# A change to a kernel

A Trainium2 kernel in Tile. Each change is traced through the code before it is run; then its result is given, and at the end why.

## The inputs

From the reference program:

~~~python
D_MODEL = 2048
BATCH = 1
SEQ = 256
DEPTH = 2
N_META = 16
BLOCK = 128
FRONT_PAD = (-N_META) % BLOCK
N_A_LAYERS = DEPTH // 2
N_B_LAYERS = DEPTH - N_A_LAYERS
RWKV_HEAD = 64
RWKV_HEADS = D_MODEL // RWKV_HEAD
LORA_DECAY = 96
LORA_ICLR = 96
LORA_VRES = 64
LORA_GATE = 256
SB_HEAD = 128
SB_HEADS = D_MODEL // SB_HEAD
D_FF = -(-8 * D_MODEL // (3 * 256)) * 256
RMS_EPS = 1e-6
GN_EPS = 64e-5
kernel_name = 'hybrid_rwkv7_stickbreaking_yoco'
_drawn_inputs = setup_inputs
def setup_inputs(seed: int = 0) -> dict:
    key = jax.random.key(seed)
    ks = iter(jax.random.split(key, 48))
    f32 = jnp.float32
    def nrm(shape, scale):
        return jax.random.normal(next(ks), shape, f32) * scale
    def unif(shape, lo, hi):
        return jax.random.uniform(next(ks), shape, f32, lo, hi)
    D, F, NA, NB = D_MODEL, D_FF, N_A_LAYERS, N_B_LAYERS
    d_in = D ** -0.5
    d_out = D ** -0.5 * (2 * DEPTH) ** -0.5
    return {
        'x': nrm((BATCH, SEQ, D), 1.0),
        'meta_tokens': nrm((N_META, D), 1.0),
        'mix_norm_g': 1.0 + nrm((DEPTH, D), 0.02),
        'ffn_norm_g': 1.0 + nrm((DEPTH, D), 0.02),
        'ffn_w_gate': nrm((DEPTH, D, F), d_in),
        'ffn_w_up': nrm((DEPTH, D, F), d_in),
        'ffn_w_down': nrm((DEPTH, F, D), F ** -0.5 * (2 * DEPTH) ** -0.5),
        'rwkv_mu': unif((NA, 6, D), 0.0, 1.0),
        'rwkv_w_r': nrm((NA, D, D), d_in),
        'rwkv_w_k': nrm((NA, D, D), d_in),
        'rwkv_w_v': nrm((NA, D, D), d_in),
        'rwkv_w_o': nrm((NA, D, D), d_out),
        'rwkv_dec_w0': unif((NA, D), -6.0, -1.0),
        'rwkv_dec_w1': nrm((NA, D, LORA_DECAY), d_in),
        'rwkv_dec_w2': nrm((NA, LORA_DECAY, D), 0.1 * LORA_DECAY ** -0.5),
        'rwkv_a_w0': nrm((NA, D), 0.1),
        'rwkv_a_w1': nrm((NA, D, LORA_ICLR), d_in),
        'rwkv_a_w2': nrm((NA, LORA_ICLR, D), 0.1 * LORA_ICLR ** -0.5),
        'rwkv_g_w1': nrm((NA, D, LORA_GATE), d_in),
        'rwkv_g_w2': nrm((NA, LORA_GATE, D), LORA_GATE ** -0.5),
        'rwkv_k_k': 0.85 + nrm((NA, D), 0.02),
        'rwkv_k_a': 1.0 + nrm((NA, D), 0.02),
        'rwkv_r_k': nrm((NA, RWKV_HEADS, RWKV_HEAD), 0.1),
        'rwkv_gn_w': 1.0 + nrm((NA, D), 0.02),
        'rwkv_gn_b': nrm((NA, D), 0.02),
        'rwkv_v_w0': 1.0 + nrm((NA - 1, D), 0.1),
        'rwkv_v_w1': nrm((NA - 1, D, LORA_VRES), d_in),
        'rwkv_v_w2': nrm((NA - 1, LORA_VRES, D), 0.1 * LORA_VRES ** -0.5),
        'kv_norm_g': 1.0 + nrm((D,), 0.02),
        'sb_w_k': nrm((D, D), d_in),
        'sb_w_v': nrm((D, D), d_in),
        'sb_k_gain': 1.0 + nrm((SB_HEAD,), 0.02),
        'sb_w_q': nrm((NB, D, D), d_in),
        'sb_q_gain': 1.0 + nrm((NB, SB_HEAD), 0.02),
        'sb_w_o': nrm((NB, D, D), d_out),
    }
def setup_inputs(seed=0):
    import zlib
    import numpy as np
    out = dict(_drawn_inputs(seed))
    spreads = {}
    factors = {'mix_norm_g': 5.106,
     'ffn_norm_g': 40.744,
     'rwkv_dec_w1': 64.0,
     'rwkv_dec_w2': 64.0,
     'rwkv_a_w0': 4.422,
     'rwkv_a_w1': 4.77,
     'rwkv_a_w2': 4.758,
     'rwkv_k_k': 200.0,
     'rwkv_k_a': 8.0,
     'rwkv_gn_w': 200.0,
     'rwkv_gn_b': 200.0,
     'kv_norm_g': 200.0,
     'sb_k_gain': 200.0,
     'sb_q_gain': 200.0,
     'rwkv_dec_w0': 3.689}
    for name, (base, spread) in spreads.items():
        noise = np.random.default_rng([zlib.crc32(name.encode()), seed]).standard_normal(out[name].shape)
        drawn = base * np.exp(spread * noise) if base else spread * noise
        out[name] = jnp.asarray(drawn.astype(out[name].dtype))
    for name, factor in factors.items():
        out[name] = (out[name] * factor).astype(out[name].dtype)
    return out
~~~

## The kernel

This version passes the check below. Parts that the changes do not touch are left out, as marked.

~~~python
import math
from contextlib import ExitStack, nullcontext
import numpy as np
import concourse.bacc as bacc
import concourse.bass as bass
import concourse.tile as tile
from concourse import mybir
from concourse.bass_utils import run_bass_kernel_spmd
F32 = mybir.dt.float32
F32R = mybir.dt.float32r
AF = mybir.ActivationFunctionType
ALU = mybir.AluOpType
# ... lines 13 to 22 left out
C = 64
# ... lines 24 to 54 left out
BUFS = {n: 2 for n in "BK AR0 G An Tt X AK BV0".split()}
# ... lines 56 to 115 left out
    def tile(self, *args, **kw):
        self.n ^= 1
        kw["tag"] = "b"
        return self.pools[1 - self.n].tile(*args, **kw)
class Builder:
# ... lines 121 to 181 left out
    def scaled(self, dst, out, rs):
        V, n = self.nc.vector, dst.shape[1]
# ... lines 184 to 188 left out
        V.tensor_tensor(dst, out[:, :n], c, ALU.add)
        V.tensor_tensor(dst, dst, rs, ALU.mult)
    def added(self, h, out):
        n = h.shape[1]
        for c in range(0, out.shape[1], n):
            self.nc.vector.tensor_tensor(h, h, out[:, c:c + n], ALU.add)
# ... lines 195 to 243 left out
    def build(self):
        tc, nc = self.tc, self.nc
        with ExitStack() as ctx:
# ... lines 247 to 252 left out
            self.rstd_p = ctx.enter_context(tc.tile_pool(name="rstd", bufs=1))
# ... lines 254 to 295 left out
    def vectors(self):
# ... lines 297 to 315 left out
        nc.vector.tensor_scalar(self.dv[:, 2 * NK:3 * NK], v16("k_a"), -1.0, 2.0,
                                ALU.mult, ALU.add)
# ... lines 318 to 320 left out
        nc.vector.tensor_scalar(self.dv[:, 3 * NK:9 * NK], self.vecs[:, 0:6 * NK], -1.0, 1.0,
                                ALU.mult, ALU.add)
# ... lines 323 to 328 left out
    def time_mix(self):
# ... lines 330 to 337 left out
        self.dram = self.hid_ctx.enter_context(
            tc.tile_pool(name="dr", bufs=2, space=bass.MemoryType.DRAM))
        self.l2 = self.hid_ctx.enter_context(
            tc.tile_pool(name="l2", bufs=2, reuse_waits="tile"))
# ... lines 342 to 344 left out
        with ExitStack() as ctx:
            sp = ctx.enter_context(tc.tile_pool(name="sp", bufs=1, reuse_waits="tile"))
            self.dq = nc.sync
            self.static = []
            self.s2 = []
            zero = sp.tile([128, 2, 2, 2, 64], F32, name="zero", tag="X", bufs=BUFS["X"])
            zero = zero.rearrange("p a b c t -> p (a b c t)")[:, :325]
            nc.gpsimd.memset(zero, 0.0)
            for i in range(2):
                st = {}
                for n, w in (("V0", 64),):
                    st[n] = sp.tile([128, w], F32, name=f"{n}_{i}", tag=f"{n}_{i}")
# ... lines 357 to 361 left out
                self.s2.append(z)
            self.blk = [sp.tile([128, 128], F32R, name="blk", tag=f"blk{i}") for i in range(2)]
            for t, n in zip(self.blk, ("blk", "blk64")):
                nc.scalar.copy(t, self.cst(n))
            self.P = sp.tile([128, 17 + 65 * NCH], F32, name="P", tag="P")
            nc.gpsimd.memset(self.P[:, 0:1], 1.0)
            nc.gpsimd.memset(self.P[:, 17:].rearrange("p (c t) -> p c t", t=65)[:, :, 0:1], 1.0)
            with tc.manual_schedule(engines={mybir.EngineType.PE, mybir.EngineType.SP}):
                self.scan(sp)
# ... lines 371 to 373 left out
    def prologue(self, hid):
        tc, nc, a = self.tc, self.nc, self.a
        V, A = nc.vector, nc.scalar
        with ExitStack() as ctx:
# ... lines 378 to 391 left out
            for k in range(0, NK, 2):
                sq = x0.tile([128, 2 * T], F32, name="sq", tag="hl")
                A.activation(sq, self.x2[k // 2], AF.Square)
                s2 = xtile()
                V.tensor_tensor(s2, sq[:, :T], sq[:, T:], ALU.add)
                nc.tensor.matmul(ss[:, :T], od, s2, start=k == 0, stop=k == NK - 2)
            for _ in range(NWARM):
                nc.tensor.matmul(warm[:, :T], od, s2, start=True, stop=True)
# ... lines 400 to 405 left out
            V.scalar_tensor_tensor(rn, ms, RMS_EPS, rn, ALU.add, ALU.mult)
            V.scalar_tensor_tensor(rn, rn, -3.0, r, ALU.add, ALU.mult)
            def mixed(i, k, out):
                u = pt.tile([128, T], F32, name="u", tag="u", bufs=NSQ)
                A.mul(u, hn[k][:, :T], self.vec(f"mu{i}", k))
                V.scalar_tensor_tensor(out, hn[k][:, 1:], self.vec(f"om{i}", k), u, ALU.mult, ALU.add)
# ... lines 412 to 451 left out
            def key_out(m, ps):
# ... lines 453 to 456 left out
                s2 = xtile() if m < NK - 1 else self.rstd_p.tile([128, T], F32, name="s2",
                                                                 tag="rstdt")
                A.activation(s2, kt, AF.Square, scale=self.vec("k_k", m))
                if m < NK - 1:
                    hs = pt.tile([128, 2 * T], F32R, name="hs", tag="hs", bufs=1)
                    A.copy(hs[:, :T], s2)
                    V.tensor_tensor(hs[:, T:], s2, hs[:, :T].bitcast(F32), ALU.subtract)
                    s2 = hs
                late.append((m, s2))
# ... lines 466 to 472 left out
            def head_sq(m, s2):
                o = 14 - 2 * (m % 8)
                out = kq[m // 8][:, :T]
                if m == NK - 1:
                    nc.tensor.matmul(out[:32], self.cst("sel")[:, o:o + 32], s2, start=False,
                                     stop=True, skip_group_check=True)
                    return
                for i in range(2):
                    nc.tensor.matmul(out, sel[:, o:o + 128], s2[:, i * T:i * T + T],
# ... lines 482 to 507 left out
            def rest():
# ... lines 509 to 541 left out
                        A.copy(t, bk[i, 0][:96, :T])
                        self.ha = hsplit(t, name)
                for j in range(2):
                    g = xtile()
                    A.activation(g, bk[5, j][:, :T], AF.Tanh, scale=0.5)
                    V.tensor_scalar(g, g, 0.5, 0.5, ALU.mult, ALU.add)
                    self.hg.append(hsplit(g, f"hg{j}"))
                yield 1
                for k in range(NK):
                    self.xr.append(mix(0, k, self.xs2))
                    yield 1
            g = rest()
            for m in range(G0, NK):
                key_out(m, self.proj(a["w_k"][m], xk))
                for _ in range(RSTEP):
                    next(g, 0)
            while next(g, 0):
                pass
            self.wx = None
    def interleave(self, make, stride, tail=None):
        gens = []
        tick = 0
        p = 0
        while gens or p < NK:
            if p == NK and tail:
                gens.append(tail)
                tail = None
            if p < NK and tick >= p * stride:
                gens.append(make(p))
                p += 1
            for g in list(gens):
                if next(g, 0) == 0:
                    gens.remove(g)
            tick += 1
    def rstd_of(self, ms):
        nc = self.nc
        r = self.rstd_p.tile([128, T], F32, name="rstd", tag="rstd")
        n = ms.shape[1]
        t = self.rstd_p.tile([128, T], F32, name="rstdt", tag="rstdt")
        nc.scalar.activation(r[:, :n], ms, AF.Ln, bias=self.eps)
        nc.scalar.activation(r[:, :n], r[:, :n], AF.Exp, scale=-0.5)
        self.newton(r[:, :n], ms, RMS_EPS, t[:, :n])
        return r[:, :n]
    def newton(self, r, x, eps, t):
        V = self.nc.vector
        V.tensor_tensor(t, r, r, ALU.mult)
        V.scalar_tensor_tensor(t, x, eps, t, ALU.add, ALU.mult)
        V.tensor_scalar(t, t, -0.5, 1.5, ALU.mult, ALU.add)
        V.tensor_tensor(r, r, t, ALU.mult)
    def scan(self, sp):
        self.sp = sp
        self.turn[1] = 0
        self.rot = (self.pfr, "fr"), (self.psc, "sc"), (self.psd, "sd")
        self.steady = False
        ring = sp.tile([128, 4096], F32, name="G", tag="G")
        self.G = ring[:, :5 * 512].rearrange("p (g h q r t) -> p g h q r t", g=5, h=2, q=2, r=2)
        self.ring = ring
        for i in range(2):
            self.nc.gpsimd.memset(ring[:, 3072 + i * 768:3328 + i * 768], 0.0)
        pairs = {p: Pair(self, p) for p in range(NK)}
        stream = self.stream(pairs)
        left = [0]
        next(stream)
        def fill(k):
            left[0] += k
            while left[0] >= 1:
                left[0] -= 1
                next(stream, 0)
        self.latest = self.outputs = self.hold = None
        self.load_low(None, pairs[0])
        for n in range(-3, NK):
            get = lambda i: pairs.get(n + i)
            A, M, B, C = get(0), get(1), get(2), get(3)
            if n == -1:
                fill(10)
            f = fill if C else lambda k: fill(k * DRAIN[n])
            self.steady = 0 <= n <= JOINED
            if self.steady:
                self.period(n, A, M, B, C, get(4), f)
                continue
# ... lines 622 to 628 stand in the diff
                A.start()
                A.states()
                A.step(1)
            elif B and not M:
                f(4)
            if B:
                B.chunk0()
                B.chunk0_out()
            if n >= NK - 2:
                fill(1)
            if A:
                A.step(2)
            if n >= NK - 2:
                fill(1)
            if B:
                B.scores(0)
# ... lines 645 to 651 stand in the diff
                fill(1)
            if A:
                A.step(4)
            if B:
                B.neg()
            if C:
                C.lora()
            if B:
                (f if C else fill)(1)
                B.bonus()
                B.tokens()
            if A:
                A.squares = A.parts(A.sq)
            f({-3: 8 + LEAD, -2: 3, -1: 9, NK - 3: 6, NK - 2: 10}.get(n, 8))
            if B and n + 2 == NK - 1:
                self.rot = self.rot[1:]
            if M:
                M.left(16)
            if A and M:
                A.deviation()
            elif A:
                A.norm()
            if n == -3:
                pop, head_sq, key_max, key_norm = self.late_keys
                head_sq(*pop())
                keys = key_max(1)
            elif n == -1:
                key_norm(1, keys)
            f(4)
            if B and not M:
                B.solve()
            if M:
                M.right(16)
            if A and M:
                A.normed(self.filled)
            if A:
                A.gate()
                A.gated()
            f(4)
            if M:
                M.left(32)
            if M and A and not B:
                for x in A.ended:
                    self.behind(x, M.cut)
            late = B and A
            if B and not late:
                B.values()
            if late:
                f(2)
                B.values()
            f(2 if late else 4)
            if M:
                if B and A:
                    self.turn[1] += 1
                M.right(32)
            self.load_low(M, get(4))
            f(4)
            if M:
                M.apply()
            f(4 if n != -1 else 2)
            if M and n >= 0:
                M.trans()
            f(4 if n not in (-1, NK - 2) else 2)
        fill(100)
    def period(self, n, A, M, B, C, D, f):
        M.inverse()
        self.split_low(A, C)
        marks = self.marks = [self.steps[-4]] if self.steps else []
        straight, across = B.score_jobs()
        if n > 0:
            zb = A.right_jobs(32)
            A.run(*zb[:2], *across[:2], *zb[2:6], *across[2:4], *zb[6:])
            A.right_sum()
        else:
            B.run(*across[:4])
        A.start()
        B.run(*straight[:2], *across[4:6], *straight[2:4], *across[6:])
        marks.append(B.mark)
        B.chunk0(A.cb)
        B.run(*straight[4:6])
        if n > 0:
            kv = M.value_jobs(A.zb[:, 256:])
# ... lines 734 to 739 left out
        if n > 0:
            M.valued()
# ... lines 742 to 753 left out
        if n > 0:
            M.left(16)
            marks.append(M.mark)
# ... lines 757 to 759 left out
            M.right(16)
            A.step(4)
            B.tokens(A.copied)
        else:
            B.turned()
            A.step(2)
            M.left(16)
# ... lines 767 to 769 left out
            M.right(16)
# ... lines 771 to 778 left out
        if n < JOINED:
            M.left(32, B.value0_jobs())
            B.valued0()
        else:
            M.left(32)
            B.values()
        f(4)
        self.load_low(M, D)
# ... lines 787 to 793 left out
        M.right(32)
# ... lines 795 to 798 left out
        M.apply()
        f(2)
        M.trans()
# ... lines 802 to 807 left out
    def load_low(self, A, C):
# ... lines 809 to 812 left out
        if C:
# ... lines 814 to 816 left out
            nc.sync.dma_start(C.rn, self.rkd[2 * p:2 * p + 2].unsqueeze(1).to_broadcast([2, 64, T]))
# ... lines 818 to 844 left out
    def rbank(self, name, after=None):
# ... lines 846 to 940 left out
    def finish_h(self, k, n0, first, gains):
# ... lines 942 to 948 left out
        else:
            nc.vector.tensor_tensor(self.sqacc[:, n0:], self.sqacc[:, n0:], sq[:, n0:], ALU.add)
# ... lines 951 to 956 left out
    def wo_first(self):
# ... lines 958 to 979 left out
        for m in range(nh + 1, NK):
            self.wo.append(self.proj(a["w_o"][m], self.o, late=m == nh + 1))
            for k in range(len(acts), min(m + 1, len(acts) + 2) if m < NK - 1 else NK):
                h = self.h[k]
                nc.vector.tensor_tensor(h, h, self.wo[k], ALU.add)
# ... lines 985 to 1026 left out
    def head_norm(self, x, n, gain, out):
# ... lines 1028 to 1042 left out
        nc.vector.scalar_tensor_tensor(t[:, :n], ms[:, :n], RMS_EPS, t[:, :n], ALU.add, ALU.mult)
        nc.vector.tensor_scalar(t[:, :n], t[:, :n], -0.5, 1.5, ALU.mult, ALU.add)
        nc.vector.scalar_tensor_tensor(y[:, :n], y[:, :n], gain, t[:, :n], ALU.mult, ALU.mult)
        nc.vector.tensor_tensor(out, x, y[:, :n], ALU.mult)
    def attention(self):
        tc, nc, a = self.tc, self.nc, self.a
        rs = self.rs
        with ExitStack() as ctx:
# ... lines 1051 to 1060 left out
            nc.vector.tensor_scalar(self.barred, self.cst("nmask"), -30000.0, -30000.0, ALU.mult, ALU.add)
# ... lines 1062 to 1096 left out
    def attn_head(self, m, K, Vv, rs, os):
        nc, a, at = self.nc, self.a, self.at
        PE, V, A = nc.tensor, nc.vector, nc.scalar
# ... lines 1100 to 1123 left out
        V.scalar_tensor_tensor(lk, z[:, :n], 0.0, e, ALU.max, ALU.add)
# ... lines 1125 to 1132 left out
        for lk in (lkh, lkl):
            PE.matmul(lt[:, :n], self.tri, lk, start=False, stop=False)
            PE.matmul(lt[:, 112:256], self.one128, lk[:, 256:400], start=False, stop=False)
            PE.matmul(two, self.one128, lk[:, 400:416].unsqueeze(1).to_broadcast([128, 2, 16]),
                      start=False, stop=lk is lkl)
        yield 1
        V.tensor_tensor(e, e, lt[:, :n], ALU.add)
# ... lines 1140 to 1153 left out
class Pair:
    def __init__(self, b, p):
        self.b, self.p, self.nc = b, p, b.nc
        self.V, self.A, self.PE = b.nc.vector, b.nc.scalar, b.nc.tensor
    def t272(self, name, n=T):
        tag = ALIAS.get(name, name)
        return self.b.sp.tile([128, n], F32, name=name, tag=tag, bufs=BUFS.get(tag, 1))
    def big(self, name, *shape):
        return self.b.sp.tile([128, *shape], F32, name=name, tag=name, bufs=BUFS.get(name, 1))
    def vec(self, name):
        return self.b.vec(name, self.p)
    def head_sums(self, name, block, x, after=None):
# ... lines 1166 to 1169 left out
    def parts(self, x):
        hs = self.b.sp.tile([128, 2 * T], F32R, name="hs", tag="hs")
# ... lines 1172 to 1174 left out
    def lora(self):
        b, p, V, A, nc = self.b, self.p, self.V, self.A, self.nc
# ... lines 1177 to 1186 left out
        V.tensor_scalar(ld, ld, 0.5 * DEC_C, 0.5 * DEC_C, ALU.mult, ALU.add)
        V.tensor_tensor_scan(L, b.cst("reset"), ld, 0.0, ALU.mult, ALU.add)
# ... lines 1189 to 1199 left out
        V.tensor_scalar(k2, ta, self.vec("k_a"), self.vec("oka"), ALU.mult, ALU.add)
# ... lines 1201 to 1217 left out
        V.scalar_tensor_tensor(AR0[:, 0:2], kk[:, :META].unsqueeze(1).to_broadcast([128, 2, META]),
                               -1.0, P[:, :META].unsqueeze(1).to_broadcast([128, 2, META]),
                               ALU.mult, ALU.mult)
        V.scalar_tensor_tensor(ARV[:, 1], kk[:, META:].rearrange("p (c t) -> p c t", t=C), -1.0,
                               Pc[:, :, :C], ALU.mult, ALU.mult)
        V.scalar_tensor_tensor(kk, ta, 1.0, kk, ALU.add, ALU.mult)
        V.tensor_tensor(self.B0[:, 0:META], kk[:, :META], Q[:, :META], ALU.mult)
        V.tensor_tensor(par(BK, 1, 0), c4(kk), c4(Q), ALU.mult)
        V.tensor_tensor(self.B0[:, 32:32 + META], k2[:, :META], Q[:, :META], ALU.mult)
        V.tensor_tensor(par(BK, 0, 1), c4(k2), c4(Q), ALU.mult)
    def after_v(self, vp):
        A = self.A
        A.copy(self.V0[:, 32:32 + META], vp[:, :META])
        A.copy(self.ARV[:, 2], vp[:, META:].rearrange("p (c t) -> p c t", t=C))
    def after_r(self, rp):
        V = self.V
        V.tensor_tensor(self.AR0[:, 2], rp[:, :META], self.P[:, 1:17], ALU.mult)
        r = V.tensor_tensor(self.ARV[:, 0], rp[:, META:].rearrange("p (c t) -> p c t", t=C),
                            self.Pc[:, :, 1:], ALU.mult)
        self.rk = self.t272("rs")
        rk = V.scalar_tensor_tensor(self.rk, rp, self.vec("hrk"), self.k2, ALU.mult, ALU.mult)
        self.rk = self.parts(self.rk)
        self.received = r, rk, self.rest
    def chunk0(self, cb=None):
        z0 = cb[:, T + 192:T + 240] if self.b.steady else self.b.rbank("z0")
        for h in HS:
            self.PE.matmul(z0[h, 0:48], self.B0[h], self.AR0[h].rearrange("p s t -> p (s t)"),
                           start=not self.b.steady, stop=True, skip_group_check=True)
        self.z0 = z0
        if not self.b.steady:
            self.chunk0_tokens((z0, z0))
    def chunk0_tokens(self, z0):
        PE, cst = self.PE, self.b.cst
        for z, h in zip(z0, HS):
            PE.matmul(z[h, 256:320], self.B0[h], cst("eye64")[h], start=True, stop=True)
        for z, h in zip(z0, HS):
            PE.matmul(z[h, 320:384], self.V0[h], cst("cen")[h, h], start=True, stop=True)
    def chunk0_out(self):
        cst, z0 = self.b.cst, self.z0
        self.V.tensor_tensor(self.pad[:, :192].rearrange("p (s x) -> p s x", s=3)[:, :, 0:META],
                             z0[:, 0:48].rearrange("p (s t) -> p s t", s=3),
                             cst("m_c0").rearrange("p (s t) -> p s t", s=3), ALU.mult)
        if not self.b.steady:
            self.BV0 = self.big("BV0", 128)
            self.A.copy(self.BV0, z0[:, 256:384])
    def score_jobs(self):
        b = self.b
        self.sb = [b.rbank("ba"), b.rbank("bb")]
        jobs = [], []
        for c in range(1, 5):
            for h in range(2):
                for s in range(2):
                    jobs[s != h].append((self.sb[h][HS[s], (c - 1) * 128:c * 128], self.BK[HS[h], c - 1, s],
                                         self.ARV[HS[h], 0:2, c - 1]))
        return jobs
    def scores(self, i, between=None):
        if i == 0:
            straight, across = self.score_jobs()
            self.sj = [x for j in range(0, 8, 2) for x in straight[j:j + 2] + across[j:j + 2]]
        self.run(*self.sj[8 * i:8 * i + 8])
        if i > 0:
            self.masks(between)
    def masks(self, between=None):
        b, p = self.b, self.p
        g0, g1 = p % 2, 2 + p % 3
        self.G0, self.G1 = b.G[:, g0], b.G[:, g1]
        self.G01 = b.G[:, g0:g1 + 1:g1 - g0]
        o1, o2 = g1 * 512, 2560 + p % 2 * 768
        five = b.ring[:, o2:o2 + 640].rearrange("p (a r t) -> p a r t", a=5, r=2)
        self.five = five
        self.G2 = five[:, :4].rearrange("p (h q) r t -> p h q r t", h=2)
        m2 = b.cst("mask2").rearrange("p (s t) -> p s t", s=2).unsqueeze(1).to_broadcast([128, 4, 2, 64])
        first = None
        for h in (1, 0):
            m = self.V.tensor_tensor(b.twice(o1 + h * 256, o2 + h * 256),
                                     self.sb[h].rearrange("p (x s t) -> p x s t", x=4, s=2), m2, ALU.mult)
            b.behind(m, first)
            first = m
        if not b.steady:
            self.blocks16(between)
    def blocks16(self, between=None):
        b = self.b
        s1 = b.dram.tile([10, 65, 64], F32, name="s1", tag="s1")
        for r in range(2):
# ... lines 1302 to 1309 stand in the diff
        return f[:, 0:1024].rearrange("n (i t) -> n i t", t=64)[:, :, 0:16]
    def neg(self):
        b = self.b
        b0 = [b.rbank("b00"), b.rbank("b01")]
        for c, h in ORDER:
            q, r = (c - 1) // 2, (c - 1) % 2
            self.PE.matmul(b0[h][HS[r], q * 64:(q + 1) * 64], self.ARV[HS[h], 1, c - 1],
                           self.BK[HS[h], c - 1, 1 - r], start=True, stop=True)
        self.An = An = self.big("An", 4, 64)
        if b.steady:
            self.chunk0_tokens(b0)
        for h in range(2):
            self.A.copy(An[:, h * 2:h * 2 + 2].rearrange("p c t -> p (c t)"), b0[h][:, :128])
        if b.steady:
            self.BV0 = self.big("BV0", 128)
            for h, r in enumerate(HS):
                self.A.copy(self.BV0[r], b0[h][r, 256:384])
    def bonus(self):
        bp = self.head_sums("bonus", self.b.blk[0], self.rk, 0)
        self.bv = self.t272("bv")
        self.V.tensor_tensor(self.bv[:, :META], self.V0[:, 32:32 + META], bp[:, :META], ALU.mult)
        c4 = lambda x: x[:, META:].rearrange("p (c t) -> p c t", t=C)
        self.b.last = self.V.tensor_tensor(c4(self.bv), self.ARV[:, 2], c4(bp), ALU.mult)
    def solve(self):
# ... lines 1334 to 1352 stand in the diff
        b = self.b
        self.Tt = self.big("Tt", 5, 64)
        for r in range(2):
            b.dq.dma_start(self.Tt[HS[r]], self.s2.rearrange("(a r) i t -> r i a t", r=2)[r, 0:64])
    def turned(self):
        b = self.b
        self.tb = tb = b.rbank("tb", 2)
        for r in range(2):
            for q in range(2):
                u = (r * 2 + q) * 128
                self.PE.transpose(tb[:, u:u + 128], self.BK[:, q * 2 + r].rearrange("p s t -> p (s t)"),
                                  b.cst("ident"))
    def tokens(self, after=None):
        b, PE, A = self.b, self.PE, self.A
        if not b.steady:
            self.turned()
        tb = self.tb
        tv = b.rbank("tv", 1)
        for q in range(2):
            PE.transpose(tv[:, q * 128:q * 128 + 128], self.ARV[:, 1, q * 2:q * 2 + 2].rearrange("p c t -> p (c t)"), b.cst("ident"))
        for q in range(2):
            PE.matmul(tv[:, 256 + q * 128:384 + q * 128], self.ARV[:, 2, q * 2:q * 2 + 2].rearrange("p c t -> p (c t)"), b.cst("cen"),
                      start=True, stop=True)
        for r in range(2):
            with b.tc.issue_after(after.ins) if after else nullcontext():
                A.copy(self.G0[:, :, :, r],
                       tb[:, r * 256:r * 256 + 256].rearrange("p (q h t) -> p h q t", q=2, h=2))
        self.AK = self.big("AK", 2, 2, 2, 64)
        A.copy(self.AK[:, :, 0], tv[:, :256].rearrange("p (q h t) -> p q h t", q=2, h=2))
        self.X = X = self.big("X", 2, 2, 2, 64)
        for r in range(2):
            A.copy(X[HS[r], r], tv[HS[r], 256:].rearrange("p (q h t) -> p q h t", q=2, h=2))
    def value_jobs(self, kv):
        self.kv = kv
        return [(kv[HS[r], (h * 2 + q) * 64:(h * 2 + q + 1) * 64], self.G2[HS[r], h, q, r], self.X[HS[r], r, q, h])
                for h in range(2) for q in range(2) for r in range(2)]
    def valued(self):
        self.A.copy(self.AK[:, :, 1], self.kv.rearrange("p (h q t) -> p q h t", q=2, h=2))
    def value0_jobs(self):
        self.k0 = k0 = self.b.rbank("k0")
        return [(k0[o, 0:64], self.SC0[h, 0:64], self.BV0[h, 64:128]) for h, o in PAIRS]
    def valued0(self):
        self.KV0 = self.big("KV0", 64)
        self.A.copy(self.KV0, self.k0[:, 0:64])
    def values(self):
        jobs = self.value_jobs(self.b.rbank("kv")[:, 0:256])
        self.run(*jobs, *self.value0_jobs())
        self.valued()
        self.valued0()
    def left(self, s, beside=()):
        b, V, PE = self.b, self.V, self.PE
        Tt, An = self.Tt, self.An
        flat = "p c t -> p (c t)"
        self.Tn = self.big("Tn", 4, 64)
        with b.tc.issue_after(b.last.ins):
            V.transpose(self.Tn.rearrange(flat), Tt[:, :4].rearrange(flat))
        yb = b.rbank(f"yb{s}")
        jobs = [(yb[r, i * 64:i * 64 + 64], An[r, i], Tt[r, i]) for i in range(4) for r in HS]
        self.run(*jobs[:2], *beside, *jobs[2:])
        wb = b.corner() if s == 16 else yb
        for h, o in PAIRS:
            w = (Tt[o, 4], self.KV0[o]) if s == 16 else (self.BV0[h, 0:64], self.WV0[h])
            self.mark = PE.matmul(wb[h, 256:320], *w, start=True, stop=True)
        self.Ys = self.big("Ys", 4, 64)
        self.cut = V.tensor_tensor(self.Ys, yb[:, :256].rearrange("p (c t) -> p c t", t=64),
                        b.cst(f"lv{s}").unsqueeze(1).to_broadcast([128, 4, 64]), ALU.mult)
        if s == 16:
            self.WV0 = self.big("WV0", 64)
            V.tensor_tensor(self.WV0, wb[:, 256:320], self.BV0[:, 64:128], ALU.add)
        else:
            self.S = self.big("S", 5, 64)
            self.A.activation(self.S[:, 1], yb[:, 256:320], AF.Copy, scale=self.pe[:, 0:1])
    def right_jobs(self, s):
        self.zb = zb = self.b.rbank(f"zb{s}")
        return [(zb[r, i * 64:i * 64 + 64], self.Tn[r, i], self.Ys[r, i]) for i in range(4) for r in HS]
    def right_sum(self):
        self.b.filled = self.V.tensor_tensor(self.Tt[:, :4], self.Tt[:, :4],
                             self.zb[:, :256].rearrange("p (c t) -> p c t", t=64), ALU.add)
    def right(self, s):
        self.run(*self.right_jobs(s))
# ... lines 1433 to 1448 left out
    def trans(self):
        b, V = self.b, self.V
# ... lines 1451 to 1457 left out
        for r in range(2):
            x = rm[r][:, :256].rearrange("p (q s t) -> p q s t", q=2, s=2)
            V.tensor_tensor(self.Mp.rearrange("p (q r) t -> p q r t", q=2)[:, :, r], x[:, :, 0],
                            b.cst("eye64").unsqueeze(1).to_broadcast([128, 2, 64]), ALU.add)
            b.last = V.tensor_tensor(self.Rh.rearrange("p (q r) t -> p q r t", q=2)[:, :, r], x[:, :, 1],
                            self.ARV[:, 0].rearrange("p (q r) t -> p q r t", q=2)[:, :, r], ALU.add)
# ... lines 1464 to 1507 left out
    def normed(self, after=None):
        V, y, sq, vb, rs2 = self.V, self.y, self.sq, self.vb, self.rs2
        self.b.behind(V.tensor_tensor(sq, rs2, rs2, ALU.mult), after)
        V.scalar_tensor_tensor(sq, vb, GN_EPS, sq, ALU.add, ALU.mult)
        V.scalar_tensor_tensor(rs2, sq, -3.0, rs2, ALU.add, ALU.mult)
        self.ended = [V.tensor_tensor(y, y, rs2, ALU.mult),
                      V.scalar_tensor_tensor(y, y, self.vec("mgn"), self.bv, ALU.mult, ALU.add)]
# ... lines 1515 to 1520 left out
    def gated(self, after=None):
        b = self.b
        o = b.kp.tile([128, T], F32, name="o", tag="kp")
        b.behind(self.V.scalar_tensor_tensor(o, self.y, self.vec("gn_b"), self.gp[:, :T], ALU.add, ALU.mult),
# ... lines 1525 to 1574 left out
~~~

## The check

Each version is built for the chip and then run in the instruction-level simulator with its race detector on. The run must end, and the outputs must be finite and agree with the reference within bounds. A version can fail by a data race, a semaphore race, a deadlock, NaN or inf, wrong values, a read of memory that it has not written, or a refusal by the build. The simulator fills memory that was never written with NaN and refuses most reads of bytes that still belong to an earlier tile. Tile gives a tile its slot at its first write; tiles of one tag take their slots in the order in which the code first writes them, while other ready work may be reordered; a deadlock over slots is found when the kernel is built. The race detector takes semaphore waits and drains, with what follows from them, as order. Queue order serves between TensorE's matmuls and transposes, except in the row-tile case below; on another engine it does not order a compute instruction's write after an earlier compute instruction's read, whatever the distance. It also counts as data races, when nothing orders them, two engines on one PSUM bank and 32-partition quadrant, reads included; two matmuls from different row tiles of one tiling mode into one bank and quadrant; and two Pool instructions in which different Q7 cores both read or both write the same 16 partitions, the cores being counted from each operand's start partition. A wait on an engine's compute instruction covers its earlier compute instructions. Most reads of SBUF or PSUM bytes last written under another tensor's name are refused, padding included.

## Change 1, to the kernel above

~~~diff
--- before.py
+++ after.py
@@ -622,7 +622,7 @@
             if n == NK - 1:
                 self.rot = self.rot[-1:]
             if M:
-                M.inverse(n != -1)
+                M.inverse()
             if A or C:
                 self.split_low(A, C)
             if A:
@@ -645,7 +645,7 @@
             if A:
                 A.step(3)
             if B:
-                B.scores(1, M.fetch if n == -1 else None)
+                B.scores(1)
                 if A or M:
                     B.solve()
             if n >= NK - 2:
@@ -1302,8 +1302,10 @@
             b.dq.dma_start(s1.rearrange("(a r) i t -> r i a t", r=2)[r, 0:64], self.five[HS[1 - r], :, r])
         if between:
             between()
-        self.As = b.sp.tile([40, 16, 16], F32, name="As", tag="As")
-        b.dq.dma_start(self.As, self.diag(s1))
+        self.As = b.sp.tile([80, 16, 16], F32, name="As", tag="As")
+        self.nc.gpsimd.memset(self.As[:, :, 15:16], 0.0)
+        for g in range(2):
+            b.dq.dma_start(self.As[40 * g:40 * g + 40, :16 - g, :16 - g], self.diag(s1)[:, g:, g:])
     @staticmethod
     def diag(t):
         f = t.rearrange("s i t -> (s i t)").rearrange("(n x) -> n x", x=16 * 65)
@@ -1334,19 +1336,20 @@
         if self.b.steady:
             self.blocks16()
         b, V, As = self.b, self.nc.gpsimd, self.As
-        Tm = b.sp.tile([40, 64], F32, name="Tm", tag="Tm")
+        Tm = b.sp.tile([80, 64], F32, name="Tm", tag="Tm")
         for i in range(1, 15):
-            n = 15 - i
-            t = Tm[:, :i * n].rearrange("p (i t) -> p i t", t=n)
-            V.tensor_tensor(t, As[:, 0:i, i:i + 1].to_broadcast([40, i, n]),
-                            As[:, i:i + 1, i + 1:].to_broadcast([40, i, n]), ALU.mult)
-            V.tensor_tensor(As[:, 0:i, i + 1:], As[:, 0:i, i + 1:], t, ALU.add)
+            n, m = 15 - i, (i + 1) // 2
+            t = Tm[:, :m * n].rearrange("p (i t) -> p i t", t=n)
+            x = V.tensor_tensor(t, As[:, 0:i:2, i:i + 1].to_broadcast([80, m, n]),
+                                As[:, i:i + 1, i + 1:].to_broadcast([80, m, n]), ALU.mult)
+            V.tensor_tensor(As[:, 0:i:2, i + 1:], As[:, 0:i:2, i + 1:], t, ALU.add)
             if i == 1:
                 V.memset(As.rearrange("p i t -> p (i t)")[:, ::17], 1.0)
     def inverse(self, fetched=True):
         b = self.b
         self.s2 = b.s2[self.p % 2]
-        b.dq.dma_start(self.diag(self.s2), self.As)
+        for g in range(2):
+            b.dq.dma_start(self.diag(self.s2)[:, g::2, g:], self.As[40 * g:40 * g + 40, 0::2, :16 - g])
         if fetched:
             self.fetch()
     def fetch(self):
~~~

### Trace

1. The hunks in order.
- Hunk 1: `M.inverse(n != -1)` becomes `M.inverse()`. At n = -1 `fetch` now runs inside `inverse`; it touches `s2` and tag `Tt` (2 slots).
- Hunk 2: `B.scores(1)` loses the `M.fetch` callback.
- Hunk 3: `As` grows from [40,16,16] to [80,16,16], gains a Pool memset of column 15, and is loaded by two DMAs from `diag(s1)`.
- Hunk 4: `Tm` grows to [80,64]; the solve loop updates rows `0:i:2` on 80 partitions.
- Hunk 5: `inverse` stores `As` to `diag(s2)` with two DMAs, one per row parity.

2. What `diag` gives. `s1` holds 10·65·64 = 41600 elements; 41600 / 1040 = 40 rows n. Element [n,i,t] lies at n·1040 + i·64 + t, with i, t < 16. Since 1040 = 16·64 + 16, these are the four 16×16 diagonal blocks of each of ten matrices. Shape [40,16,16].

3. Loads, hunk 3. g = 0: `As[0:40, :16, :16]` from `diag(s1)[:, 0:, 0:]`, both [40,16,16]. g = 1: `As[40:80, :15, :15]` from `diag(s1)[:, 1:, 1:]`, both [40,15,15]. With A a block, the upper half U holds U[i,t] = A[i+1,t+1]. Dtypes match, partitions come from dim 0, and the reads stay inside the area that the old load read.

Written bytes of `As` after the memset and both loads: partitions 0–39 whole; partitions 40–79 rows 0–14 columns 0–14 by DMA, column 15 of all 16 rows by the memset. Not written: partitions 40–79, row 15, columns 0–14.

4. Is that gap ever read? Reads in the loop, i from 1 to 14:
- `As[:, 0:i:2, i:i+1]`: even rows below i, highest row 12, column i ≤ 14.
- `As[:, i:i+1, i+1:]`: row i ≤ 14, columns i+1 to 15; column 15 of the upper half is the memset's zero.
- `As[:, 0:i:2, i+1:]`: even rows below i.
- The memset `[:, ::17]` writes offsets 0, 17, …, 255, so [15,15], and reads nothing.
- The store `As[40:80, 0::2, :15]` reads rows 0, 2, …, 14.

Row 15 is read on no partition of the upper half, so nothing unwritten is read.

5. The memset against the g = 0 load. Both write column 15 of partitions 0–39. If the memset landed last, A[i,15] would be lost. The code writes the memset first, on the same tile, and Tile tracks write-after-write and makes the DMA wait on the Pool semaphore. The g = 1 load is disjoint from both. The memset is the first write of the new `As` (one slot), so it waits for the release of the previous pair's tile, whose last readers are the two stores in `inverse`.

6. Shapes in the loop. `0:i:2` has (i+1)//2 = m rows.
- i = 1: m = 1, n = 14, 14 elements.
- i = 2: m = 1, n = 13.
- i = 7: m = 4, n = 8, 32 elements; i = 9: m = 5, n = 6, 30.
- i = 14: m = 7, n = 1.

The largest is 32, inside `Tm`'s 64 columns. Bytes per partition are unchanged: 1024 for `As`, 256 for `Tm`. All operands are SBUF fp32 starting at partition 0, with three dims after slicing, which GpSimd may use.

7. The arithmetic. The old loop does, at step i, row r += A[r,i]·row i for r < i, columns above i. Row i is only changed at steps above i, so at step i it is still the loaded row. Each row r therefore evolves alone, from itself and loaded rows. Leaving odd rows untouched is harmless: row i is original at step i for either parity.

Lower half: even rows 0–14 get all steps r < i ≤ 14, as before. Upper half: U row r (even) is A row r+1. Step i uses U[r,i] = A[r+1,i+1] and U[i,i+1:] = A[i+1,i+2:], the old step i+1 for row r+1. Old steps needed by A row r+1 run from r+2 to 14, so i from r+1 to 13; all are present. The extra step i = 14 touches only column 15: zero plus a finite value times zero. Column 15 is not stored for g = 1.

The diagonal: U[j,j] = A[j+1,j+1], set to 1 by the same `::17` memset. The loop reads only entries with column above row, so the diagonal takes no part. Values match operation for operation.

8. Pool ordering. Consecutive Pool instructions now span 80 partitions, cores 0–4. The Trainium skill, GPSIMD Engine Reference, warns that consecutive Pool instructions are no barrier between cores and that core k serves partitions 16k to 16k+15. Every Pool operand here, the new memset included, starts at partition 0, so each group of 16 partitions always meets the same core. The halves starting at partition 40 are addressed by DMAs only. Dependences between the loop's instructions go through `As` and `Tm`, which Tile tracks.

9. Stores, hunk 5. g = 0: `diag(s2)[:, 0::2, 0:]` [40,8,16] from `As[0:40, 0::2, :16]`. g = 1: `diag(s2)[:, 1::2, 1:]` [40,8,15] from `As[40:80, 0::2, :15]`; U[r,t] goes to [r+1,t+1], its true place. Even and odd rows are disjoint, so the two DMAs do not overlap.

Not stored now: column 0 of the odd rows of each block. Those entries lie below the diagonal. `fetch` reads all 64 columns, off-block entries included, which neither version's `inverse` writes; so `s2` is filled beforehand. `zero` is 325 wide and 128·325 = 41600, the whole of `s2`. The copy itself lies in lines 357 to 361, left out. The old store wrote A[r,0] there; the strictly upper structure that the loop assumes makes it zero, though `mask2` is not printed. `fetch` waits on both stores through the tile's history.

10. Hunks 1 and 2, at n = -1: A is absent, M is pair 0, B is pair 1. Before, the SP order was store to `s2`, pair 1's writes to `s1`, `M.fetch`, load of `As`. Now `fetch` directly follows the stores. Does it need anything issued later? It needs the stores, which need pair 0's solve, issued at n = -2 by `if B and not M: B.solve()`. It needs a `Tt` slot: this is the first `Tt`, with two slots free. No cycle forms; the fixed SP order only delays what follows. `between` is None and `if between` skips it.

11. Can the new memset block the Pool queue? In `blocks16` for pair p+1 it waits on the stores of pair p's `inverse`. In `period`, `M.inverse()` is the first line, ahead of `solve`; outside it, `M.inverse()` precedes `B.scores(1)`. Those stores wait only on Pool work written earlier. The load then waits on the memset, later in SP order than the stores. The chain runs forward in program order.

12. Weighing. No certain fault follows from the steps. The riskiest new accesses are the read of column 15 in the upper half, closed by `memset(self.As[:, :, 15:16], 0.0)`, and the unstored column 0 of odd rows in `s2`, which rests on the zero fill whose size matches in step 9. The unwritten row 15 is never read. The forecast is a pass.

Verdict before the run: it passes the check (chance of passing: 88 in 100).

### Result

The version passed the check.

## Why change 1 passed

A near version read memory that it had not written, or went out of bounds:

~~~text
RuntimeError: Attempt to read data for sbuf tensor As_2336 (id: 578) accessed memory that's potentially conflicting with
  - whi_1926 (line 157, 
~~~

From that version to this one:

~~~diff
--- before.py
+++ after.py
@@ -1304,4 +1304,5 @@
             between()
         self.As = b.sp.tile([80, 16, 16], F32, name="As", tag="As")
+        self.nc.gpsimd.memset(self.As[:, :, 15:16], 0.0)
         for g in range(2):
             b.dq.dma_start(self.As[40 * g:40 * g + 40, :16 - g, :16 - g], self.diag(s1)[:, g:, g:])
~~~

The change splits the solve so that partitions 40 to 79 of `As` hold each block shifted by one row and one column. The second load, `self.As[40 * g:40 * g + 40, :16 - g, :16 - g]` with g = 1, fills only 15 × 15 entries, while the loop reads `As[:, i:i + 1, i + 1:]` and `As[:, 0:i:2, i + 1:]` up to column 15 on all 80 partitions. The line `self.nc.gpsimd.memset(self.As[:, :, 15:16], 0.0)` writes that column under the name `As` before the first read.

The near version lacks only that line. Its message says a read of `As_2336` met memory conflicting with `whi_1926`. It names no instruction; the read is likely the first Pool `tensor_tensor`, at i = 1, which takes row 1, columns 2 to 15, whose column 15 on the upper partitions still held the earlier tile's bytes. The deciding rule is the check's own, echoed by the message: most reads of bytes last written under another tensor's name are refused.

Column 15 of the upper half feeds only itself and is not stored, since the store takes `:16 - g`, so stale bytes there would likely not reach the output on a chip (not run). The 40-partition kernel needed no memset because its one load filled all of `As`.

The trace in hindsight. Steps 3 and 4 decided it: they listed the bytes of `As` that the second load leaves unwritten, found column 15 covered by the memset, and found the unwritten part of row 15 unread. No step's conclusion is found false, but two wordings are: the diff has four hunks, the last holding both `solve` and `inverse`, where step 1 counts five; and the stores of step 11 do not wait only on Pool work, since each also follows the `fetch` of two pairs earlier that read the same `s2`, which still runs forward in program order. Step 9 rested on left-out lines, the zero fill of `s2` and the shape of `mask2`; the pass shows in the simulator that the unstored column 0 of odd rows holds an acceptable value. The pass also settles that the earlier `fetch` of step 10 and the memset's slot wait of step 11 form no cycle at build.

To carry over. When a tile is widened and part of it is loaded by a smaller DMA, list the bytes that load leaves out and compare them with every slice the compute loop reads over all partitions. For most reads, bytes that are read but never affect the result still need a write under the tile's name.
